# A change to a kernel

A Trainium2 kernel in raw Bass. Each change is traced through the code before it is run; then its result is given, and at the end why.

## The inputs

From the reference program:

~~~python
D_MODEL = 1024
BATCH = 1
SEQ = 1024
DEPTH = 1
DEC_BATCH = 8
DEC_SEQ = 1
PAST_LEN = 1024
PAGE_SIZE = 128
DA_HEADS = 4
DA_QK_DIM = 64
DA_V_DIM = 2 * DA_QK_DIM
FX_HEADS = 8
FX_DIM = 64
DA_Q_COLS = DA_HEADS * 2 * DA_QK_DIM
DA_K_COLS = DA_HEADS * 2 * DA_QK_DIM
DA_V_COLS = DA_HEADS * DA_V_DIM
FX_COLS = FX_HEADS * FX_DIM
D_IN = DA_Q_COLS + DA_K_COLS + DA_V_COLS + 3 * FX_COLS + FX_HEADS
MIX_WIDTH = DA_HEADS * DA_V_DIM + FX_HEADS * FX_DIM
D_FF = 2816
CONV_W = 3
ROPE_THETA = 10000.0
Q_BLOCK = 128
NORM_EPS = 1e-6
kernel_name = "hymba_diff_fox_convffn_step"
_drawn_inputs = setup_inputs
def setup_inputs(seed: int = 0) -> dict:
    key = jax.random.key(seed)
    ks = iter(jax.random.split(key, 40))
    f32 = jnp.float32
    nrm = lambda shape, s=1.0: jax.random.normal(next(ks), shape, f32) * s
    n_pages = PAST_LEN // PAGE_SIZE
    n_pool = (DEC_BATCH * n_pages * 5) // 4
    perm = jax.random.permutation(next(ks), n_pool)[:DEC_BATCH * n_pages]
    page_table = perm.reshape(DEC_BATCH, n_pages).astype(jnp.int32)
    return {
        "x_prompt": nrm((BATCH, SEQ, D_MODEL)),
        "x_sample": nrm((DEC_BATCH, DEC_SEQ, D_MODEL)),
        "cache_diff_k": nrm((DEPTH, n_pool, PAGE_SIZE, DA_HEADS, 2 * DA_QK_DIM)),
        "cache_diff_v": nrm((DEPTH, n_pool, PAGE_SIZE, DA_HEADS, DA_V_DIM)),
        "cache_fox_k": nrm((DEPTH, n_pool, PAGE_SIZE, FX_HEADS, FX_DIM)),
        "cache_fox_v": nrm((DEPTH, n_pool, PAGE_SIZE, FX_HEADS, FX_DIM)),
        "cache_fox_logf": jax.nn.log_sigmoid(3.0 + nrm((DEPTH, n_pool, PAGE_SIZE, FX_HEADS))),
        "state_ffn_conv": nrm((DEPTH, DEC_BATCH, CONV_W - 1, D_FF)),
        "page_table": page_table,
        "attn_pre_g": 1.0 + nrm((DEPTH, D_MODEL), 0.02),
        "w_in": nrm((DEPTH, D_MODEL, D_IN), D_MODEL ** -0.5),
        "b_f": 3.0 + nrm((DEPTH, FX_HEADS), 0.1),
        "lam_q1": nrm((DEPTH, DA_QK_DIM), 0.1),
        "lam_k1": nrm((DEPTH, DA_QK_DIM), 0.1),
        "lam_q2": nrm((DEPTH, DA_QK_DIM), 0.1),
        "lam_k2": nrm((DEPTH, DA_QK_DIM), 0.1),
        "subln_g": 1.0 + nrm((DEPTH, DA_V_DIM), 0.02),
        "w_o": nrm((DEPTH, MIX_WIDTH, D_MODEL), MIX_WIDTH ** -0.5),
        "attn_post_g": 1.0 + nrm((DEPTH, D_MODEL), 0.02),
        "ffn_pre_g": 1.0 + nrm((DEPTH, D_MODEL), 0.02),
        "w_gate": nrm((DEPTH, D_MODEL, D_FF), D_MODEL ** -0.5),
        "w_up": nrm((DEPTH, D_MODEL, D_FF), D_MODEL ** -0.5),
        "conv_w": nrm((DEPTH, CONV_W, D_FF), CONV_W ** -0.5),
        "conv_b": nrm((DEPTH, D_FF), 0.02),
        "w_down": nrm((DEPTH, D_FF, D_MODEL), D_FF ** -0.5),
        "ffn_post_g": 1.0 + nrm((DEPTH, D_MODEL), 0.02),
    }
def setup_inputs(seed=0):
    import zlib
    import numpy as np
    out = dict(_drawn_inputs(seed))
    spreads = {}
    factors = {'lam_q2': 8.0,
     'subln_g': 3.59,
     'attn_post_g': 3.51,
     'ffn_pre_g': 2.781,
     'conv_b': 5.025,
     'ffn_post_g': 16.997,
     'cache_fox_logf': 2.99}
    for name, (base, spread) in spreads.items():
        noise = np.random.default_rng([zlib.crc32(name.encode()), seed]).standard_normal(out[name].shape)
        drawn = base * np.exp(spread * noise) if base else spread * noise
        out[name] = __import__('jax').numpy.asarray(drawn.astype(out[name].dtype))
    for name, factor in factors.items():
        out[name] = (out[name] * factor).astype(out[name].dtype)
    return out
~~~

## The kernel

This version passes the check below. Parts that the changes do not touch are left out, as marked.

~~~python
import math
from contextlib import ExitStack
import numpy as np
import concourse.bass as bass
from concourse import mybir
F32 = mybir.dt.float32
F32R = mybir.dt.float32r
BF16 = mybir.dt.bfloat16
I32 = mybir.dt.int32
ALU = mybir.AluOpType
ACT = mybir.ActivationFunctionType
AX = mybir.AxisListType.X
P = 128
D = 1024
KC = D // P
SEQ = 1024
NT = SEQ // P
DB = 8
TOK = SEQ + DB
THIRD = TOK // 3
PAGES = 8
PAST = PAGES * P
NPOOL = DB * PAGES * 5 // 4
MAPS = 8
HD = 64
GRP = MAPS * HD
FF = 2816
FC = FF // P
EPS = 1e-6
LAM_INIT = 0.8 - 0.6 * math.exp(0.0)
SCALE = HD ** -0.5
NEG = -1e37
THETA = 10000.0
# ... lines 34 to 40 stand in the diff
C_END = C_SELH + MAPS * P
def shape_constants():
    c = np.zeros((P, C_END), np.float32)
    i = np.arange(P)
    c[:, C_ID:C_ID + P] = np.eye(P)
    c[:, C_MASK:C_MASK + P] = np.where(i[None, :] <= i[:, None], 0.0, NEG)
    c[:, C_SUFFIX:C_SUFFIX + P] = i[:, None] > i[None, :]
    c[:, C_ONES:C_ONES + P] = 1.0
    col = np.arange(GRP)
    m = i % MAPS
    diff = i < HD
# ... lines 52 to 56 left out
    half = HD // 2
    inv = np.float32(THETA) ** (-np.arange(half, dtype=np.float32) / np.float32(half))
    for t in range(NT + 1):
        pos = (t * P + i if t < NT else np.full(P, PAST)).astype(np.float32)
        ang = (pos[:, None] * inv[None, :]).astype(np.float32).astype(np.float64)
        at = C_ROPE + t * P
# ... lines 63 to 65 left out
    for h in range(MAPS):
        c[h, C_SELH + h * P:C_SELH + (h + 1) * P] = 1.0
        c[LO_ROW + h, C_SELH + h * P:C_SELH + (h + 1) * P] = 1.0
# ... lines 69 to 72 left out
    def at(self, off, name, cols, dt=F32):
        assert off + (2 if dt == BF16 else 4) * cols <= 212800, (name, off + 4 * cols)
        key = (off, name, cols, dt)
        if key not in self.made:
            self.made[key] = self._make(off, name, cols, dt)
        return self.made[key]
# ... lines 79 to 81 left out
def view(tensor, **dims):
    names = list(dims)
    return tensor[:, :].rearrange("p (%s) -> p %s" % (" ".join(names), " ".join(names)),
                             **{n: dims[n] for n in names[:-1]})
HT_BYTES = 4 * KC * TOK
R_HI, R_LO = 0, HT_BYTES
R_ID = 2 * HT_BYTES + 512
R_SMALL = R_ID + 512
R_F = R_SMALL + 256
R_PT = R_F + 864
R_OS = R_SMALL + 1408
R_FREE = R_OS + 4 * D
R_LF = R_OS + 1024
R_OT = 4 * (12 * SEQ + 4 * SEQ)
R_WO = R_FREE + 4 * NT * D
R_ZS = R_FREE + 4 * (4 * KC * GRP + 6 * GRP + 6 * GRP + (NT + 1) * P + KC * P)
R_SCORES = R_ZS + 4 * (6 * GRP + 8 * GRP)
def project(nc, io, place):
    ht_hi = view(place.at(R_HI, "ht_hi", KC * TOK, F32R), k=KC, t=TOK)
    ht_lo = view(place.at(R_LO, "ht_lo", KC * TOK, F32R), k=KC, t=TOK)
    ht_hi_f = ht_hi.bitcast(F32)
    ident = place.at(R_ID, "ident", P)
    o = R_FREE
    w_hi = view(place.at(o, "w_hi", 2 * KC * GRP, F32R), s=2, k=KC, n=GRP); o += 8 * KC * GRP
    w_lo = view(place.at(o, "w_lo", 2 * KC * GRP, F32R), s=2, k=KC, n=GRP); o += 8 * KC * GRP
    RAW = 3
    raw = view(place.at(o, "w_raw", RAW * 2 * GRP), s=RAW, k=2, n=GRP); o += 4 * RAW * 2 * GRP
    zst = view(place.at(o, "z_stage", 2 * GRP), s=2, n=GRP); o += 8 * GRP
    zraw = view(place.at(o, "z_raw", 2 * GRP), s=2, n=GRP); o += 8 * GRP
    tmp = view(place.at(o, "rope_tmp", 2 * GRP), s=2, n=GRP); o += 8 * GRP
    rope = view(place.at(o, "rope", (NT + 1) * P), t=NT + 1, n=P); o += 4 * (NT + 1) * P
    hsp = view(place.at(o, "h_sample", KC * P, F32R), k=KC, m=P); o += 4 * KC * P
    assert o == R_ZS
# ... lines 115 to 123 stand in the diff
    small = place.at(R_SMALL, "small", 64)
    ssq, ms, rstd, expo, b_f = (small[:, 9 * n:9 * n + 9] for n in range(5))
    b_f = b_f[:, 0:MAPS]
    f_sb = place.at(R_F, "f_tmp", 3 * (NT + 1) * MAPS)
    junk = scores
    ptab = io["pt_sb"]
    HALF = GRP // 2
# ... lines 131 to 137 stand in the diff
    z_done, z_copy = map(sem, ["z_done", "z_copy"])
    stored = [sem("stored0"), sem("stored1")]
    zs_stored, qs_stored = map(sem, ["zs_stored", "qs_stored"])
    qbc_in = [sem("qbc_in0"), sem("qbc_in1")]
    kp_in = [sem(f"kp_in{s}") for s in range(KP)]
# ... lines 143 to 152 stand in the diff
    is_rope = lambda i, t: ORDER[i] in (QA, KA)
    uses_zraw = lambda i, t: is_rope(i, t) or t == NT
    zr_count = [0]
    for i, t in steps:
# ... lines 157 to 197 stand in the diff
            def load_page(g):
                b, n = divmod(g, PAGES)
                if n == 0:
                    if b >= 2:
                        sp.wait_ge(mult_done, (b - 1) * PAGES)
                    sp.dma_start(qbc[:, b % 2, :], io["qs_dram"][b:b + 1, :].to_broadcast([P, 2 * GRP])).then_inc(qbc_in[b % 2], 16)
                if g >= KP:
                    sp.wait_ge(red_done, g - KP + 1)
                page = sp.value_load(ptab[0:1, g:g + 1], min_val=0, max_val=NPOOL - 1)
                for kind, cache in enumerate((io["c_dk"], io["c_fk"])):
                    sp.dma_start(kpage[:, g % KP, kind * GRP:(kind + 1) * GRP],
                                 cache[bass.ds(page * P, P), :]).then_inc(kp_in[g % KP], 16)
            sp.wait_ge(consts_in, 64)
            q = 16
            for i, t in steps[PG0 * NS:]:
                while q < 24 and ((q - RAW) // 4 - 1, (q - RAW) % 4) < (i, t):
                    load_w(q)
                    q += 1
                for g in pages_at.get((i, t), []):
                    load_page(g)
            sp.wait_ge(lf_in, 16 * DB * PAGES)
            sp.wait_ge(f_stored, 32)
            sp.wait_ge(zs_stored, 16 * 4)
        @block.gpsimd
# ... lines 222 to 228 stand in the diff
                pool.tensor_scalar(ms[0:n, t:t + 1], ssq[0:n, t:t + 1], 1.0 / D, EPS, ALU.mult, ALU.add).then_inc(ms_done, 1)
                pool.wait_ge(ms_done, t + 1)
                pool.tensor_tensor(rstd[0:n, t:t + 1], ms[0:n, t:t + 1], expo[0:n, t:t + 1], ALU.pow).then_inc(rstd_done, 1)
            pool.wait_ge(consts_in, 64)
            with pool.Fori(0, DB * PAGES) as g:
                page = pool.value_load(ptab[0:1, bass.ds(g, 1)], min_val=0, max_val=NPOOL - 1)
                pool.dma_start(lf[:, bass.ds(g, 1), :], io["c_lf"][bass.ds(page * P, P), :].rearrange("p (a h) -> p a h", a=1)).then_inc(lf_in, 16)
            for g in range(DB * PAGES):
                b = g // PAGES
                if g % PAGES == 0:
                    pool.wait_ge(qbc_in[b % 2], 16 * (b // 2 + 1))
                pool.wait_ge(kp_in[g % KP], 32 * (g // KP + 1))
                pool.tensor_tensor(kpage[:, g % KP, :], kpage[:, g % KP, :], qbc[:, b % 2, :], ALU.mult).then_inc(mult_done, 1)
        @block.scalar
# ... lines 243 to 252 stand in the diff
                    act.wait_ge(tr_done, 2 * t + half + 1)
                    src = PS[:, 4 + 2 * (t % 2) + half, 0:4 * n].rearrange("p (k n) -> p k n", n=n)
                    dst = (ht_hi[:, 4 * half:4 * half + 4, t * P:t * P + n] if t < NT else
# ... lines 256 to 261 stand in the diff
                act.wait_ge(raw_in[q % RAW], 16 * (q // RAW + 1))
# ... lines 263 to 279 stand in the diff
                act.wait_ge(proj_done, j + 1)
                bank = PS[:, j % 4, :]
                slot = (i * NT + t) % 2
                if uses_zraw(i, t) and zr_count[j - 1] and j >= 2:
                    act.wait_ge(z_done, zr_count[j - 1])
                if t == NT:
                    act.activation(zraw[0:DB, j % 2, :], bank[LO_ROW:LO_ROW + DB, :], ACT.Copy).then_inc(evac, 1)
                elif is_rope(i, t):
                    act.activation(zraw[:, j % 2, :], bank, ACT.Copy).then_inc(evac, 1)
                else:
                    act.wait_ge(stored[slot], 16 * ((i * NT + t) // 2))
                    act.activation(zst[:, slot, :], bank, ACT.Copy).then_inc(evac, 1)
# ... lines 292 to 294 left out
                if t < NT:
                    def pending(i=i, t=t, j=j, slot=slot, blk=blk):
                        if is_rope(i, t):
                            act.wait_ge(z_done, zr_count[j + 1])
                        else:
                            act.wait_ge(evac, j + 1)
                        dst = (io["q_dram"][t * P:(t + 1) * P, (blk == QF) * GRP:(blk == QF) * GRP + GRP]
                               if blk in (QA, QF) else out_of[blk][t * P:(t + 1) * P, :])
                        act.dma_start(dst, zst[:, slot, :]).then_inc(stored[slot], 16)
                elif blk in outs_of:
                    def pending(i=i, blk=blk):
                        act.wait_ge(z_done, zr_count[(i + 1) * NS])
                        act.dma_start(outs_of[blk], zs[0:DB, blk, :]).then_inc(zs_stored, 16)
                if i < 5 and t < 4:
                    w_split(4 * (i + 1) + t)
                if (i, t) == (5, 1):
                    act.wait_ge(f_step, 3)
                    act.activation(f_sb[:, 72:144], f_sb[:, 72:144], ACT.Exp).then_inc(f_step, 1)
                    act.wait_ge(f_step, 4)
                    act.activation(f_sb[:, 144:216], f_sb[:, 72:144], ACT.Ln, bias=1.0).then_inc(f_step, 1)
                if (i, t) == (5, 3):
                    act.wait_ge(f_step, 6)
                    act.dma_start(io["o_flf"].rearrange("(t p) h -> p t h", p=P),
                                  f_sb[:, 0:64].rearrange("p (t h) -> p t h", h=MAPS)).then_inc(f_stored, 16)
                    act.dma_start(io["o_sflf"], f_sb[0:DB, 64:72]).then_inc(f_stored, 16)
            pending()
            for s in range(2):
                act.wait_ge(stored[s], 16 * 6 * NT // 2)
# ... lines 323 to 354 stand in the diff
                sl = (slice(None), i % 2, slice(2 * pair, 2 * pair + 2), slice(None))
                dve.tensor_tensor(w_lo[sl], raw[:, q % RAW, :, :], w_hi[sl].bitcast(F32), ALU.subtract).then_inc(w_lo_done, 1)
            for q in range(4):
                w_split(q)
            rs = 0
            fs = 0
            for j, (i, t) in enumerate(steps):
                blk = ORDER[i]
                n = P if t < NT else DB
                if i < 5 and t < 4:
                    w_split(4 * (i + 1) + t)
                if uses_zraw(i, t):
                    dve.wait_ge(evac, j + 1)
                    if zr_count[j]:
                        dve.wait_ge(z_done, zr_count[j])
                    src = zraw[0:n, j % 2, :]
                    if t == NT:
                        ins = dve.tensor_tensor(zs[0:DB, blk, :], PS[0:DB, j % 4, :], src, ALU.add)
                        if is_rope(i, t):
# ... lines 374 to 376 left out
                            src = zs[0:DB, blk, :]
                        else:
                            ins.then_inc(z_done, 1)
                    if is_rope(i, t):
                        xv = src.rearrange("p (m h c) -> p m h c", m=MAPS, h=2)
                        cos = rope[0:n, t:t + 1, 0:HD].to_broadcast([n, MAPS, HD])
                        sin = rope[0:n, t:t + 1, HD:2 * HD].to_broadcast([n, MAPS, HD])
                        t1 = tmp[0:n, 0, :].rearrange("p (m c) -> p m c", c=HD)
                        t2 = tmp[0:n, 1, :].rearrange("p (m h c) -> p m h c", m=MAPS, h=2)
                        dve.tensor_tensor(t1, src.rearrange("p (m c) -> p m c", c=HD), cos, ALU.mult).then_inc(rope_step, 1)
                        dve.tensor_tensor(t2[:, :, 0, :], xv[:, :, 1, :], sin[:, :, 0:HD // 2], ALU.mult).then_inc(rope_step, 1)
                        dve.tensor_tensor(t2[:, :, 1, :], xv[:, :, 0, :], sin[:, :, HD // 2:HD], ALU.mult).then_inc(rope_step, 1)
                        rs += 3
                        dve.wait_ge(rope_step, rs)
                        if t < NT:
                            slot = (i * NT + t) % 2
                            if i * NT + t >= 2:
                                dve.wait_ge(stored[slot], 16 * ((i * NT + t) // 2))
                            dst = zst[:, slot, :]
                        else:
                            dst = src
                        last = dve.tensor_tensor(dst, tmp[0:n, 0, :], tmp[0:n, 1, :], ALU.add)
# ... lines 399 to 409 stand in the diff
                                      ALU.add).then_inc(f_step, 1)
                    dve.wait_ge(f_step, 2)
                    dve.scalar_tensor_tensor(f_sb[:, 72:144], f_sb[:, 0:72], -1.0, f_sb[:, 0:72], ALU.mult, ALU.min).then_inc(f_step, 1)
                if (i, t) == (5, 2):
                    dve.wait_ge(f_step, 5)
                    dve.scalar_tensor_tensor(f_sb[:, 0:72], f_sb[:, 0:72], 0.0, f_sb[:, 144:216], ALU.min, ALU.subtract).then_inc(f_step, 1)
                for g in pages_at.get((i, t), []):
                    dve.wait_ge(mult_done, g + 1)
                    dve.tensor_reduce(scores[:, :].rearrange("p (k g m) -> p k g m", k=2, m=MAPS)[:, :, g, :], kpage[:, g % KP, :].rearrange("p (k m c) -> p k m c", k=2, c=HD),
                                      AX, ALU.add).then_inc(red_done, 1)
        @block.tensor
        def _(pe):
            pe.wait_ge(consts_in, 64)
            for t in range(NS):
                n = P if t < NT else DB
                pe.wait_ge(xn_done, t + 1)
                for half in range(2):
                    if t >= 2:
# ... lines 428 to 445 stand in the diff
                if j >= 4:
                    pe.wait_ge(evac, j - 3)
                    if zr_count[j - 3]:
                        pe.wait_ge(z_done, zr_count[j - 3])
                parts = ([(ht_hi, w_hi), (ht_hi, w_lo), (ht_lo, w_hi)] if t < NT else [(hsp, w_hi), (hsp, w_lo)])
                for k in range(KC):
                    for n, (a, w) in enumerate(parts):
                        at = a[:, k, t * P:(t + 1) * P] if t < NT else a[:, k, :]
# ... lines 454 to 459 stand in the diff
    scores = place.at(R_SCORES, "scores", 2 * DB * PAGES * MAPS)
    sc5 = scores[:, :].rearrange("p (k b n m) -> p k b n m", k=2, b=DB, m=MAPS)
    sck = scores[:, :].rearrange("p (k c) -> p k c", k=2)
    f_sb = place.at(R_F, "f_tmp", 3 * (NT + 1) * MAPS)
    lf = view(place.at(R_LF, "lf_pages", DB * PAGES * MAPS), b=DB, n=PAGES * MAPS)
    small = place.at(R_SMALL, "small", 64)
    o = R_FREE
    epad = view(place.at(o, "e_pad", 2 * DB * PAGES * HD), k=2, g=DB * PAGES, c=HD); o += 8 * DB * PAGES * HD
    VP = 6
    vpage = view(place.at(o, "v_page", VP * 2 * GRP), s=VP, n=2 * GRP); o += 8 * VP * GRP
    consts = place.at(o, "consts", C_ROPE - C_SUFFIX); o += 4 * (C_ROPE - C_SUFFIX)
    suffix, ones = consts[:, 0:P], consts[:, P:2 * P]
    hm = consts[:, C_HM - C_SUFFIX:C_HM - C_SUFFIX + GRP]
    selb = consts[:, C_SELB - C_SUFFIX:C_SELB - C_SUFFIX + DB]
    sgn = consts[:, C_SIGN - C_SUFFIX:C_SIGN - C_SUFFIX + 2]
# ... lines 475 to 486 left out
    PS = io["PS"]
# ... lines 488 to 490 left out
    sem = lambda n: io["ctx"].enter_context(nc.semaphore("d_" + n))
    consts_in, zeroed, v_step, fb_done, mt_done, nm_done, e_done, lc_done = map(
        sem, ["consts_in", "zeroed", "v_step", "fb_done", "mt_done", "nm_done", "e_done", "lc_done"])
    pads_ready, padded, sel_done, lam_step = map(sem, ["pads_ready", "padded", "sel_done", "lam_step"])
    vp_in = [sem(f"vp_in{s}") for s in range(VP)]
    v_used = sem("v_used")
    diag8 = ident[0:DB, 0:DB].rearrange("p (k b m) -> p k b m", k=1, m=1).to_broadcast([DB, 2, DB, MAPS])
    with nc.Block() as block:
        @block.sync
        def _(sp):
            sp.dma_start(consts[:, :], io["consts"][:, C_SUFFIX:C_ROPE]).then_inc(consts_in, 16)
            for n, name in enumerate(("lam_q1", "lam_k1", "lam_q2", "lam_k2")):
                sp.dma_start(lamv[:, n, :], io[name].to_broadcast([P, HD])).then_inc(consts_in, 16)
            for g in range(DB * PAGES):
# ... lines 505 to 507 left out
                for kind, cache in enumerate((io["c_dv"], io["c_fv"])):
# ... lines 509 to 511 left out
        def _(pool):
            pool.memset(epad[:, :, :, :], 0.0).then_inc(zeroed, 1)
        @block.scalar
        def _(act):
# ... lines 516 to 521 left out
            act.wait_ge(zeroed, 1)
            act.wait_ge(e_done, 2)
            for b in range(DB):
                act.activation(epad[:, 1, b * PAGES:(b + 1) * PAGES, b * MAPS:(b + 1) * MAPS], sc5[:, 1, b, :, :], ACT.Copy).then_inc(padded, 1)
        @block.vector
        def _(dve):
# ... lines 528 to 532 left out
            dve.wait_ge(consts_in, 80)
            step(dve.tensor_tensor(prod[0:DB, 0:GRP], zs[0:DB, QA, :], zs[0:DB, KA, :], ALU.mult))
            step(dve.tensor_tensor(prod[0:DB, GRP:], zs[0:DB, QF, :], zs[0:DB, KF, :], ALU.mult))
            step(dve.tensor_reduce(snew[0:DB, :], prod[0:DB, :].rearrange("p (m c) -> p m c", c=HD), AX, ALU.add))
            step(dve.scalar_tensor_tensor(npad[0:DB, :].rearrange("p (k b m) -> p k b m", k=2, b=DB)[:, 0],
                                          snew[0:DB, 0:MAPS].rearrange("p (b m) -> p b m", b=1).to_broadcast([DB, DB, MAPS]), SCALE,
                                          diag8[:, 0], ALU.mult, ALU.mult))
            step(dve.scalar_tensor_tensor(npad[0:DB, :].rearrange("p (k b m) -> p k b m", k=2, b=DB)[:, 1],
                                          snew[0:DB, MAPS:].rearrange("p (b m) -> p b m", b=1).to_broadcast([DB, DB, MAPS]), SCALE,
                                          diag8[:, 1], ALU.mult, ALU.mult))
            step(dve.tensor_tensor(lfpad[0:DB, :].rearrange("p (b m) -> p b m", b=DB),
                                   f_sb[0:DB, 64:72].rearrange("p (b m) -> p b m", b=1).to_broadcast([DB, DB, MAPS]),
# ... lines 545 to 549 left out
            dve.tensor_reduce(lsum, lamv[:, 4:6, :], AX, ALU.add).then_inc(lam_step, 1)
            dve.wait_ge(lam_step, 4)
            step(dve.tensor_scalar(lam, lsum[:, 0:1], lsum[:, 1:2], LAM_INIT, ALU.subtract, ALU.add))
# ... lines 553 to 555 left out
            step(dve.scalar_tensor_tensor(sck[:, 1, :], sck[:, 1, :], SCALE, FB, ALU.mult, ALU.add))
# ... lines 557 to 562 left out
            step(dve.tensor_scalar(diag[:, :], ident[:, :], mx, -1.0, ALU.mult, ALU.mult))
# ... lines 564 to 566 left out
            for k in range(2):
                nb = negm[:, :].rearrange("p (k b n m) -> p k b n m", k=2, b=DB, n=1)[:, k].to_broadcast([P, DB, PAGES, MAPS])
                step(dve.tensor_tensor(sc5[:, k], sc5[:, k], nb, ALU.add))
            assert count[0] == io["D_SUB"]
            step(dve.tensor_tensor(npad[0:DB, :], npad[0:DB, :], negm[0:DB, :], ALU.add))
# ... lines 572 to 579 left out
            dve.wait_ge(zeroed, 1)
            for b in range(DB):
                dve.tensor_copy(epad[:, 0, b * PAGES:(b + 1) * PAGES, b * MAPS:(b + 1) * MAPS], sc5[:, 0, b, :, :]).then_inc(padded, 1)
# ... lines 583 to 586 left out
            dve.wait_ge(v_used, DB * PAGES)
# ... lines 588 to 593 left out
        def _(pe):
            pe.wait_ge(consts_in, 80)
# ... lines 596 to 605 left out
            pe.transpose(MT[:, 0:P], m1[:, :], ident[:, :]).then_inc(mt_done, 1)
# ... lines 607 to 626 left out
def output_weights(place):
    parts = (("wo_raw", R_WO, F32), ("wo_hi", R_WO + 4 * KC * D, F32R), ("wo_lo", R_WO, F32R))
    return [view(place.at(at, name, KC * D, dt), k=KC, n=D) for name, at, dt in parts]
def attend(nc, io, place):
    ident = place.at(R_ID, "ident", P)
    small = place.at(R_SMALL, "small", 64)
    neg_lam = small[:, 50:51]
    f_sb = place.at(R_F, "f_tmp", 3 * (NT + 1) * MAPS)
# ... lines 635 to 662 left out
    PS = io["PS"]
    sem = lambda n: io["ctx"].enter_context(nc.semaphore("b_" + n))
    load_in = [sem("load_in0"), sem("load_in1")]
    consts_in, consts_done, ones_done, lft_done, cb_step = map(sem, ["consts_in", "consts_done", "ones_done", "lft_done", "cb_step"])
    t_done, t_hi, t_lo, v_hi_done, v_ready = map(sem, ["t_done", "t_hi", "t_lo", "v_hi_done", "v_ready"])
    zero_done, pv_copy, ot_done = map(sem, ["zero_done", "pv_copy", "ot_done"])
    wo_in = sem("wo_in")
    qk_done, max_step, max_done, exp_done, a_step, a_ready, pv_done, o_done = map(
        sem, ["qk_done", "max_step", "max_done", "exp_done", "a_step", "a_ready", "pv_done", "o_done"])
# ... lines 672 to 700 left out
    with nc.Block() as block:
        @block.sync
        def _(sp):
            sp.dma_start(craw, io["consts"][:, C_ID:C_ID + 2 * P]).then_inc(consts_in, 16)
            sp.dma_start(selraw, io["consts"][:, C_SELH:C_SELH + MAPS * P]).then_inc(consts_in, 16)
            for u in range(UNITS):
# ... lines 707 to 710 left out
                for m in range(2):
                    for twice in range(2):
                        for dst, src, c in ((kd, k, kc), (qd, q, qc)):
                            sp.dma_start(dst[:, u % 2, m, :, twice * HD:(twice + 1) * HD],
                                         src[:, c + m * HD:c + (m + 1) * HD].rearrange("(t p) c -> p t c", p=P)).then_inc(load_in[u % 2], 16)
# ... lines 716 to 721 left out
        def _(pool):
            pool.memset(cb[:, :].bitcast(F32), 0.0).then_inc(ones_done, 1)
            pool.memset(ones, 1.0).then_inc(ones_done, 1)
            for G in range(NJ // 2):
# ... lines 726 to 737 left out
                pool.tensor_tensor(vl[:, u % 2, :, :], vr[:, u % 2, :, :], vh[:, u % 2, :, :].bitcast(F32), ALU.subtract).then_inc(v_ready, 1)
# ... lines 739 to 742 left out
        def _(act):
            b = 0
            act.wait_ge(consts_in, 32)
            act.activation(cid[:, :], craw[:, 0:P], ACT.Copy).then_inc(consts_done, 1)
            act.activation(cmask[:, :], craw[:, P:2 * P], ACT.Copy).then_inc(consts_done, 1)
            act.activation(selh[:, :, :], selraw.rearrange("p (h n) -> p h n", n=P), ACT.Copy).then_inc(consts_done, 1)
            def prep_hi(n, u):
# ... lines 750 to 753 left out
                act.activation(hi_dst(n, u), PS[:, 4 + b % 3, :], ACT.Copy).then_inc(t_hi, 1)
                b += 1
            def v_hi(u):
# ... lines 757 to 759 left out
                act.activation(vh[:, u % 2, :, :], vr[:, u % 2, :, :], ACT.Copy).then_inc(v_hi_done, 1)
            def evac(G):
# ... lines 762 to 765 left out
                act.activation(ot[0:w, :, :].rearrange("p q n -> p (q n)"), PS[0:w, 7, 0:2 * P], ACT.Copy).then_inc(pv_copy, 1)
# ... lines 767 to 769 left out
            for J in range(NJ + 3):
                if J < NJ and prep_at(J) is not None:
                    prep_hi(prep_at(J), jobs[J][0] + 1)
                if 1 <= J <= NJ:
                    G, half = divmod(J - 1, 2)
                    for c, nblk in blocks_of(jobs[J - 1][1]):
# ... lines 776 to 778 left out
                        act.activation(ath[:, G % 2, c:c + nblk, half * P:(half + 1) * P],
                                       PS[:, 4 + b % 3, 0:nblk * P].rearrange("p (k q) -> p k q", q=P), ACT.Copy).then_inc(t_hi, 1)
                        b += 1
                if J < NJ:
                    u, t, maps = jobs[J]
                    for m in maps:
# ... lines 785 to 792 left out
                        act.activation(probs[:, 2 * (J % 2) + k, 0:n], PS[:, 2 * (M % 2):2 * (M % 2) + 2, :].rearrange("p b c -> p (b c)")[:, 0:n],
                                       ACT.Exp, bias=stat[:, J % 8, k:k + 1], scale=SCALE,
                                       accum_out=stat[:, J % 8, 2 + k:3 + k]).then_inc(exp_done, 1)
# ... lines 796 to 800 left out
        def _(dve):
# ... lines 802 to 814 left out
            def prep_lo(n, u):
# ... lines 816 to 818 left out
                src, cols = PS[:, 4 + b % 3, :], slice(half * 512, (half + 1) * 512)
                if kind == 0:
                    dst = ks[HD:, u % 2, m, cols]
                    dve.tensor_tensor(dst, src[HD:, :], dst.bitcast(F32), ALU.subtract).then_inc(t_lo, 1)
                else:
                    dve.tensor_tensor(ql[:, u % 2, m, cols], src, qh[:, u % 2, m, cols].bitcast(F32), ALU.subtract).then_inc(t_lo, 1)
# ... lines 825 to 835 left out
            for J in range(NJ + 4):
                if 1 <= J <= NJ and jobs[J - 1][0] < 4:
# ... lines 838 to 845 left out
                    dve.scalar_tensor_tensor(asum[:, (J - 1) % 2, 0:n], probs[:, p0 + 1, 0:n], st[:, 6:7], probs[:, p0, 0:n],
                                             ALU.mult, ALU.add).then_inc(a_ready, 1)
# ... lines 848 to 862 left out
                if 1 <= J <= NJ:
                    for c, nblk in blocks_of(jobs[J - 1][1]):
                        dve.wait_ge(t_hi, b + 1)
                        G, half = divmod(J - 1, 2)
                        sl = (slice(None), G % 2, slice(c, c + nblk), slice(half * P, (half + 1) * P))
                        dve.tensor_tensor(atl[sl], PS[:, 4 + b % 3, 0:nblk * P].rearrange("p (k q) -> p k q", q=P), ath[sl].bitcast(F32),
                                          ALU.subtract).then_inc(t_lo, 1)
# ... lines 870 to 876 left out
        def _(pe):
# ... lines 878 to 920 left out
            def turn(J):
# ... lines 922 to 927 left out
                src = asum[:, J % 2, :] if u < 4 else probs[:, 2 * (J % 2), :]
# ... lines 929 to 969 left out
def merge(nc, io, place):
    ident = place.at(R_ID, "ident", P)
    ht_hi = view(place.at(R_HI, "ht_hi", KC * TOK, F32R), k=KC, t=TOK)
    ht_lo = view(place.at(R_LO, "ht_lo", KC * TOK, F32R), k=KC, t=TOK)
# ... lines 974 to 981 left out
    junk = view(place.at(o, "squares", 2 * D), s=2, n=D); o += 8 * D
# ... lines 983 to 987 left out
    PS = io["PS"]
    sem = lambda n: io["ctx"].enter_context(nc.semaphore("c_" + n))
    consts_in, consts_done, zeroed, w_hi_done, w_lo_done = map(sem, ["consts_in", "consts_done", "zeroed", "w_hi_done", "w_lo_done"])
    x_in = [sem("x_in0"), sem("x_in1")]
    x2_stored = [sem("x2_stored0"), sem("x2_stored1")]
    a_sq, a_rstd, a_norm, pool_step, t_done, t_hi, t_lo, b_done = map(
        sem, ["a_sq", "a_rstd", "a_norm", "pool_step", "t_done", "t_hi", "t_lo", "b_done"])
    y_sq, y_rstd, y_scaled, x2_done, x2_sq, x2_rstd, h_done = map(
        sem, ["y_sq", "y_rstd", "y_scaled", "x2_done", "x2_sq", "x2_rstd", "h_done"])
    NS = NT + 1
# ... lines 998 to 1009 left out
    with nc.Block() as block:
        @block.sync
        def _(sp):
            sp.dma_start(g_sub[:, :], io["subln_g"].to_broadcast([P, P])).then_inc(consts_in, 16)
            sp.dma_start(g_post[:, :], io["attn_post_g"].to_broadcast([P, D])).then_inc(consts_in, 16)
            sp.dma_start(g_pre[:, :], io["ffn_pre_g"].to_broadcast([P, D])).then_inc(consts_in, 16)
            for t in range(NS + 1):
                if t < NS:
                    if t >= 2:
                        sp.wait_ge(x2_done, t - 1)
                    src = io["x"][t * P:(t + 1) * P, :] if t < NT else io["xs"]
                    sp.dma_start(xr[0:rows(t), t % 2, :], src).then_inc(x_in[t % 2], 16)
# ... lines 1022 to 1028 left out
        def _(pool):
            n_step = 0
            def rstd(t, cs, width, done):
                nonlocal n_step
                n = rows(t)
                pool.tensor_scalar(st[0:n, 1, cs], st[0:n, 0, cs], 1.0 / width, EPS, ALU.mult, ALU.add).then_inc(pool_step, 1)
# ... lines 1035 to 1037 left out
            pool.memset(st[:, 3, :], -0.5).then_inc(zeroed, 1)
            pool.wait_ge(zeroed, 1)
# ... lines 1040 to 1052 left out
        def _(act):
            b = 0
            def hi(t):
                nonlocal b
                n = rows(t)
                for half in range(2):
                    act.wait_ge(t_done, b + 1)
                    src = PS[:, 4 + b % 4, 0:4 * n].rearrange("p (k n) -> p k n", n=n)
                    act.activation(ht_hi[:, 4 * half:4 * half + 4, t * P:t * P + n], src, ACT.Copy).then_inc(t_hi, 1)
                    b += 1
            def a_squares(v):
                n = rows(v)
                for k in range(4):
# ... lines 1066 to 1070 left out
                    act.activation(junk[0:n, 1, 0:P], attn(v)[:, k * P:(k + 1) * P], ACT.Square, accum_out=st[0:n, 0, c:c + 1]).then_inc(a_sq, 1)
            for v in range(2):
                a_squares(v)
            for k in range(KC):
                act.activation(w_hi[:, k, :], w_raw[:, k, :], ACT.Copy).then_inc(w_hi_done, 1)
# ... lines 1076 to 1078 left out
            for t in range(NS + 1):
                u = t - 1
                if u >= 0:
# ... lines 1082 to 1087 left out
                    act.activation(junk[0:n, 0, :], y_of(u), ACT.Square, accum_out=st[0:n, 0, Y + u % 2:Y + u % 2 + 1]).then_inc(y_sq, 1)
                if t + 1 < NS:
                    hi(t + 1)
                if u >= 0:
# ... lines 1092 to 1097 left out
                    act.activation(junk[0:n, 0, :], x2[0:n, u % 2, :], ACT.Square, accum_out=st[0:n, 0, X + u % 2:X + u % 2 + 1]).then_inc(x2_sq, 1)
                    hi(u)
        @block.vector
        def _(dve):
            b = 0
            def lo(t):
                nonlocal b
                n = rows(t)
                for half in range(2):
                    dve.wait_ge(t_hi, b + 1)
                    src = PS[:, 4 + b % 4, 0:4 * n].rearrange("p (k n) -> p k n", n=n)
                    sl = (slice(None), slice(4 * half, 4 * half + 4), slice(t * P, t * P + n))
                    dve.tensor_tensor(ht_lo[sl], src, ht_hi[sl].bitcast(F32), ALU.subtract).then_inc(t_lo, 1)
# ... lines 1111 to 1118 left out
            dve.wait_ge(consts_in, 48)
# ... lines 1120 to 1122 left out
            for k in range(KC):
                dve.wait_ge(w_hi_done, k + 1)
                dve.tensor_tensor(w_lo[:, k, :], w_raw[:, k, :], w_hi[:, k, :].bitcast(F32), ALU.subtract).then_inc(w_lo_done, 1)
# ... lines 1126 to 1128 left out
            for t in range(NS + 1):
# ... lines 1130 to 1134 left out
                if u >= 0:
# ... lines 1136 to 1143 left out
                    dve.wait_ge(x_in[u % 2], 16 * (u // 2 + 1))
                    dve.tensor_tensor(row, row, xr[0:m, u % 2, :], ALU.add).then_inc(x2_done, 1)
# ... lines 1146 to 1185 left out
def ffn(nc, io, place):
    ident = place.at(R_ID, "ident", P)
    ht_hi = view(place.at(R_HI, "ht_hi", KC * TOK, F32R), k=KC, t=TOK)
    ht_lo = view(place.at(R_LO, "ht_lo", KC * TOK, F32R), k=KC, t=TOK)
# ... lines 1190 to 1220 left out
    PS = io["PS"]
    sem = lambda n: io["ctx"].enter_context(nc.semaphore("e_" + n))
    raw_in, wd_in, x2_in, stored = [[sem(f"{n}{s}") for s in range(2)] for n in ("raw_in", "wd_in", "x2_in", "stored")]
    rows_ready, cst_t, cst_done, zeroed, gu_hi, gu_lo, wdh, wdl = map(
        sem, ["rows_ready", "cst_t", "cst_done", "zeroed", "gu_hi", "gu_lo", "wdh", "wdl"])
    gate_done, up_done, g_evac, c_init, conv_step, conv_done, gelu_done, mul_done, a_hi_done, a_lo_done, tail_done = map(
        sem, ["gate_done", "up_done", "g_evac", "c_init", "conv_step", "conv_done", "gelu_done", "mul_done", "a_hi_done", "a_lo_done", "tail_done"])
# ... lines 1228 to 1232 left out
    NS = NT + 1
# ... lines 1234 to 1240 left out
    with nc.Block() as block:
# ... lines 1242 to 1284 left out
        def _(pool):
# ... lines 1286 to 1293 left out
            for f in range(FC + 2):
# ... lines 1295 to 1297 left out
                for q in down_halves(f):
                    pool.wait_ge(wdh, q + 1)
                    sl = (slice(None), q // 2 % 2, slice(q % 2 * 512, q % 2 * 512 + 512))
# ... lines 1301 to 1365 left out
        def _(dve):
            def sums(g):
                for n in range(PER):
# ... lines 1369 to 1373 left out
                    dst, src = acc[:, d, i * THIRD:(i + 1) * THIRD], PS[:, 6 + k % 2, 0:THIRD]
# ... lines 1375 to 1493 left out
def build(nc, io):
    with ExitStack() as ctx:
        io["ctx"] = ctx
        place = Place(nc, 16544)
        io["PS"] = ctx.enter_context(nc.psum_tensor("PS", [P, 8, 512], F32))
# ... lines 1499 to 1502 left out
        io.update(D_PADS=6, D_M1=12, D_DIAG=15, D_SUB=18, D_PN=20, D_L=24, D_GATED=28)
# ... lines 1504 to 1506 left out
def kernel(**inputs):
# ... lines 1508 to 1510 left out
    arrays, io = {}, {}
# ... lines 1512 to 1514 left out
        io[name] = nc.dram_tensor(f"in_{name}", a.shape, mybir.dt.from_np(a.dtype), kind="ExternalInput").ap()
    consts = shape_constants()
    arrays["in_consts"] = consts
    io["consts"] = nc.dram_tensor("in_consts", consts.shape, F32, kind="ExternalInput").ap()
    for short, name in _ALIAS.items():
        io[short] = io[name]
    for name, _ in _OUTS:
        io[name] = nc.dram_tensor(f"out_{name}", _FLAT[name], F32, kind="ExternalOutput").ap()
# ... lines 1523 to 1525 left out
~~~

## The check

Each version is built for the chip and then run in the instruction-level simulator with its race detector on. The run must end, and the outputs must be finite and agree with the reference within bounds. A version can fail by a data race, a semaphore race, a deadlock, NaN or inf, wrong values, a read of memory that it has not written, or a refusal by the build. The simulator fills memory that was never written with NaN and refuses most reads of bytes that still belong to an earlier tile. The race detector takes semaphore waits and drains, with what follows from them, as order. Queue order serves between TensorE's matmuls and transposes, except in the row-tile case below; on another engine it does not order a compute instruction's write after an earlier compute instruction's read, whatever the distance. It also counts as data races, when nothing orders them, two engines on one PSUM bank and 32-partition quadrant, reads included; two matmuls from different row tiles of one tiling mode into one bank and quadrant; and two Pool instructions in which different Q7 cores both read or both write the same 16 partitions, the cores being counted from each operand's start partition. A wait on an engine's compute instruction covers its earlier compute instructions. Most reads of SBUF or PSUM bytes last written under another tensor's name are refused, padding included.

## Change 1, to the kernel above

~~~diff
--- before.py
+++ after.py
@@ -34,7 +34,7 @@
 LO_ROW = 32
 QA, KA, QF, KF, VA, VF = range(6)
 BLOCK_COL = {QA: 0, KA: 512, VA: 1024, QF: 1536, KF: 2048, VF: 2560}
-ORDER = [QA, KA, QF, KF, VA, VF]
+ORDER = [QA, QF, KA, KF, VA, VF]
 F_COL = 3072
 C_ID, C_MASK, C_SUFFIX, C_ONES, C_HM, C_SELB, C_SIGN, C_ROPE, C_SELH = (
     0, 128, 256, 384, 512, 1024, 1032, 1040, 1040 + 9 * P)
@@ -115,9 +115,10 @@
     zs = view(place.at(o, "z_sample", 6 * GRP), g=6, n=GRP); o += 4 * 6 * GRP
     KP = 4
     kpage = view(place.at(o, "k_page", KP * 2 * GRP), s=KP, n=2 * GRP)
-    x_sb = view(place.at(o, "x", 2 * D), s=2, n=D)
-    xn = place.at(o + 8 * D, "xn", D)
-    g_bc = place.at(o + 12 * D, "g_bc", D); o += 4 * KP * 2 * GRP
+    XS = 3
+    x_sb = view(place.at(o, "x", XS * D), s=XS, n=D)
+    xn = view(place.at(o + 12 * D, "xn", 2 * D), s=2, n=D)
+    g_bc = place.at(o + 20 * D, "g_bc", D); o += 4 * KP * 2 * GRP
     assert o == R_SCORES
     scores = place.at(o, "scores", DB * PAGES * 16); o += 4 * DB * PAGES * 16
     qbc = view(place.at(o, "q_bc", 2 * 2 * GRP), s=2, n=2 * GRP); o += 16 * GRP
@@ -131,7 +132,7 @@
     w_v = io["w_in"].rearrange("(k p) n -> p k n", p=P)
     sem = lambda n: io["ctx"].enter_context(nc.semaphore("a_" + n))
     consts_in, ssq_done, ms_done, rstd_done = map(sem, ["consts_in", "ssq_done", "ms_done", "rstd_done"])
-    x_in = [sem("x_in0"), sem("x_in1")]
+    x_in = [sem(f"x_in{s}") for s in range(XS)]
     xn_done, tr_done, hi_done, lo_done = map(sem, ["xn_done", "tr_done", "hi_done", "lo_done"])
     raw_in = [sem(f"raw_in{s}") for s in range(RAW)]
     w_hi_done, w_lo_done, proj_done, evac, rope_step = map(sem, ["w_hi_done", "w_lo_done", "proj_done", "evac", "rope_step"])
@@ -143,10 +144,12 @@
     mult_done, red_done, zeroed = map(sem, ["mult_done", "red_done", "zeroed"])
     lf_in = sem("lf_in")
     lf = view(place.at(R_LF, "lf_pages", DB * PAGES * MAPS), g=DB * PAGES, h=MAPS)
+    f_prod, ft_done = map(sem, ["f_prod", "ft_done"])
     f_in, wf_done, f_done, f_step, f_stored = map(sem, ["f_in", "wf_done", "f_done", "f_step", "f_stored"])
     PS = io["PS"]
     wf_hi = w_hi[:, 1, 0, 0:KC * MAPS].rearrange("p (k n) -> p k n", n=MAPS)
     wf_lo = w_lo[:, 1, 0, 0:KC * MAPS].rearrange("p (k n) -> p k n", n=MAPS)
+    ft = qbc[0:MAPS, :, :].rearrange("p s n -> p (s n)")[:, 0:TOK]
     wf_raw = tmp[:, 0, 0:KC * MAPS].rearrange("p (k n) -> p k n", n=MAPS)
     NS = NT + 1
     steps = [(i, t) for i in range(6) for t in range(NS)]
@@ -157,41 +160,42 @@
         zr_count.append(zr_count[-1] + uses_zraw(i, t))
     out_of = {KA: io["o_dk"], VA: io["o_dv"], KF: io["o_fk"], VF: io["o_fv"]}
     outs_of = {KA: io["o_sdk"], VA: io["o_sdv"], KF: io["o_sfk"], VF: io["o_sfv"]}
-    PG0 = 3
+    PG0 = 2
     pages_at = {}
-    per = (DB * PAGES + 3 * NS - 1) // (3 * NS)
+    per = -(-DB * PAGES // ((6 - PG0) * NS))
     for n in range(DB * PAGES):
         pages_at.setdefault((PG0 + n // per // NS, n // per % NS), []).append(n)
     with nc.Block() as block:
         @block.sync
         def _(sp):
+            def load_x(t):
+                if t >= XS:
+                    sp.wait_ge(xn_done, t - XS + 1)
+                n = P if t < NT else DB
+                src = io["x"][t * P:t * P + P, :] if t < NT else io["xs"]
+                sp.dma_start(x_sb[0:n, t % XS, :], src).then_inc(x_in[t % XS], 16)
+            load_x(0)
+            sp.dma_start(g_bc[:, :], io["attn_pre_g"].to_broadcast([P, D])).then_inc(consts_in, 16)
             sp.dma_start(ident[:, :], io["consts"][:, C_ID:C_ID + P]).then_inc(consts_in, 16)
-            sp.dma_start(rope[:, :, :], io["consts"][:, C_ROPE:C_SELH].rearrange("p (t n) -> p t n", n=P)).then_inc(consts_in, 16)
-            sp.dma_start(g_bc[:, :], io["attn_pre_g"].to_broadcast([P, D])).then_inc(consts_in, 16)
+            load_x(1)
+            load_x(2)
             sp.dma_start(wf_raw, w_v[:, :, F_COL:F_COL + MAPS]).then_inc(f_in, 16)
             sp.dma_start(b_f, io["b_f"].to_broadcast([P, MAPS])).then_inc(f_in, 16)
             sp.dma_start(ptab[0:1, :], io["page_table"]).then_inc(consts_in, 16)
-            def load_x(t):
-                if t >= 2:
-                    sp.wait_ge(xn_done, t - 1)
-                n = P if t < NT else DB
-                src = io["x"][t * P:t * P + P, :] if t < NT else io["xs"]
-                sp.dma_start(x_sb[0:n, t % 2, :], src).then_inc(x_in[t % 2], 16)
+            sp.dma_start(rope[:, :, :], io["consts"][:, C_ROPE:C_SELH].rearrange("p (t n) -> p t n", n=P)).then_inc(consts_in, 16)
             def load_w(q):
                 i, pair = divmod(q, 4)
                 if q >= RAW:
                     sp.wait_ge(w_lo_done, q - RAW + 1)
                 c = BLOCK_COL[ORDER[i]]
                 sp.dma_start(raw[:, q % RAW, :, :], w_v[:, 2 * pair:2 * pair + 2, c:c + GRP]).then_inc(raw_in[q % RAW], 16)
-            load_x(0)
-            load_x(1)
-            for q in range(RAW):
-                load_w(q)
-            for t in range(2, NS):
+            for t in range(XS, NS):
                 load_x(t)
+                if t < 2 * XS:
+                    load_w(t - XS)
             for q in range(RAW, 16):
                 load_w(q)
-            sp.wait_ge(z_done, zr_count[3 * NS])
+            sp.wait_ge(z_done, zr_count[PG0 * NS])
             for n, g in enumerate((QA, QF)):
                 sp.dma_start(io["qs_dram"][:, n * GRP:n * GRP + GRP], zs[0:DB, g, :]).then_inc(qs_stored, 16)
             sp.wait_ge(qs_stored, 32)
@@ -222,7 +226,8 @@
         def _(pool):
             pool.memset(expo, -0.5).then_inc(zeroed, 1)
             pool.memset(hsp.bitcast(F32), 0.0).then_inc(zeroed, 1)
-            pool.wait_ge(zeroed, 2)
+            pool.memset(f_sb[:, 208:216], 0.0).then_inc(zeroed, 1)
+            pool.wait_ge(zeroed, 1)
             for t in range(NS):
                 n = P if t < NT else DB
                 pool.wait_ge(ssq_done, t + 1)
@@ -243,10 +248,10 @@
         def _(act):
             def square(t):
                 n = P if t < NT else DB
-                act.wait_ge(x_in[t % 2], 16 * (t // 2 + 1))
+                act.wait_ge(x_in[t % XS], 16 * (t // XS + 1))
                 if t:
                     act.wait_ge(ssq_done, t)
-                act.activation(junk[0:n, :], x_sb[0:n, t % 2, :], ACT.Square, accum_out=ssq[0:n, t:t + 1]).then_inc(ssq_done, 1)
+                act.activation(junk[0:n, :], x_sb[0:n, t % XS, :], ACT.Square, accum_out=ssq[0:n, t:t + 1]).then_inc(ssq_done, 1)
             def hi_part(t):
                 n = P if t < NT else DB
                 for half in range(2):
@@ -256,6 +261,7 @@
                            hsp[:, 4 * half:4 * half + 4, 0:n])
                     if t == NT:
                         act.wait_ge(zeroed, 2)
+                        act.activation(ht_hi[:, 4 * half:4 * half + 4, SEQ:], src, ACT.Copy).then_inc(hi_done, 1)
                     act.activation(dst, src, ACT.Copy).then_inc(hi_done, 1)
             def w_split(q):
                 i, pair = divmod(q, 4)
@@ -263,17 +269,22 @@
                 if i >= 2:
                     act.wait_ge(proj_done, NS * (i - 1))
                 if i == 1:
-                    act.wait_ge(f_done, 1)
+                    act.wait_ge(f_prod, 1)
                 act.activation(w_hi[:, i % 2, 2 * pair:2 * pair + 2, :], raw[:, q % RAW, :, :], ACT.Copy).then_inc(w_hi_done, 1)
+            square(0)
+            square(1)
             act.wait_ge(f_in, 32)
             act.activation(wf_hi, wf_raw, ACT.Copy).then_inc(wf_done, 1)
-            square(0)
-            for t in range(1, NS):
+            for t in range(2, NS):
                 square(t)
-                hi_part(t - 1)
+                hi_part(t - 2)
+                if 4 <= t < 4 + RAW:
+                    w_split(t - 4)
+            hi_part(NT - 1)
             hi_part(NT)
-            for q in range(4):
-                w_split(q)
+            w_split(3)
+            act.wait_ge(f_prod, 1)
+            act.activation(ft.rearrange("p (i n) -> p i n", n=THIRD), PS[0:MAPS, 4:7, 0:THIRD], ACT.Copy).then_inc(ft_done, 1)
             pending = None
             for j, (i, t) in enumerate(steps):
                 blk = ORDER[i]
@@ -323,32 +334,35 @@
         @block.vector
         def _(dve):
             dve.wait_ge(consts_in, 64)
-            dve.wait_ge(f_in, 32)
-            dve.wait_ge(wf_done, 1)
-            dve.tensor_tensor(wf_lo, wf_raw, wf_hi.bitcast(F32), ALU.subtract).then_inc(wf_done, 1)
             def lo_part(t):
                 n = P if t < NT else DB
                 for half in range(2):
-                    dve.wait_ge(hi_done, 2 * t + half + 1)
+                    dve.wait_ge(hi_done, 2 * t + half + 1 if t < NT else 2 * (t + half + 1))
                     src = PS[:, 4 + 2 * (t % 2) + half, 0:4 * n].rearrange("p (k n) -> p k n", n=n)
                     sl = slice(4 * half, 4 * half + 4)
                     if t < NT:
                         hi, dst = ht_hi_f[:, sl, t * P:t * P + n], ht_lo[:, sl, t * P:t * P + n]
                     else:
                         hi, dst = hsp[:, sl, 0:n].bitcast(F32), hsp[:, sl, LO_ROW:LO_ROW + n]
+                    if t == NT:
+                        dve.tensor_tensor(ht_lo[:, sl, SEQ:], src, ht_hi_f[:, sl, SEQ:], ALU.subtract)
                     dve.tensor_tensor(dst, src, hi, ALU.subtract).then_inc(lo_done, 1)
             def norm(t):
                 n = P if t < NT else DB
                 dve.wait_ge(rstd_done, t + 1)
-                if t:
-                    dve.wait_ge(tr_done, 2 * t)
-                dve.scalar_tensor_tensor(xn[0:n, :], x_sb[0:n, t % 2, :], rstd[0:n, t:t + 1], g_bc[0:n, :],
+                if t >= 2:
+                    dve.wait_ge(tr_done, 2 * t - 2)
+                dve.scalar_tensor_tensor(xn[0:n, t % 2, :], x_sb[0:n, t % XS, :], rstd[0:n, t:t + 1], g_bc[0:n, :],
                                          ALU.mult, ALU.mult).then_inc(xn_done, 1)
             norm(0)
-            for t in range(1, NS):
+            norm(1)
+            for t in range(2, NS):
                 norm(t)
-                lo_part(t - 1)
+                lo_part(t - 2)
+            lo_part(NT - 1)
             lo_part(NT)
+            dve.wait_ge(wf_done, 1)
+            dve.tensor_tensor(wf_lo, wf_raw, wf_hi.bitcast(F32), ALU.subtract).then_inc(wf_done, 1)
             def w_split(q):
                 i, pair = divmod(q, 4)
                 dve.wait_ge(w_hi_done, q + 1)
@@ -399,11 +413,10 @@
                         last.then_inc(z_done, 1)
                 if (i, t) == (0, NT):
                     dve.wait_ge(f_done, 1)
-                    dve.tensor_copy(f_sb[:, 144:216], PS[:, 4, 0:72]).then_inc(f_step, 1)
+                    dve.wait_ge(zeroed, 3)
+                    dve.tensor_copy(f_sb[:, 144:208], PS[:, 7, 0:64])
+                    dve.tensor_copy(f_sb[0:DB, 208:216], PS[0:DB, 7, 64:72]).then_inc(f_step, 1)
                     dve.wait_ge(f_step, 1)
-                    dve.tensor_tensor(f_sb[0:DB, 208:216], PS[LO_ROW:LO_ROW + DB, 4, 64:72],
-                                      f_sb[0:DB, 208:216], ALU.add).then_inc(wf_done, 1)
-                    dve.wait_ge(wf_done, 3)
                     dve.tensor_tensor(f_sb[:, 0:72].rearrange("p (t h) -> p t h", h=MAPS),
                                       f_sb[:, 144:216].rearrange("p (t h) -> p t h", h=MAPS),
                                       b_f.rearrange("p (a h) -> p a h", a=1).to_broadcast([P, NS, MAPS]),
@@ -428,18 +441,16 @@
                         pe.wait_ge(lo_done, 2 * (t - 2) + half + 1)
                     for k in range(4):
                         c = (4 * half + k) * P
-                        ins = pe.transpose(PS[:, 4 + 2 * (t % 2) + half, k * n:k * n + n], xn[0:n, c:c + P], ident[0:n, 0:n])
+                        ins = pe.transpose(PS[:, 4 + 2 * (t % 2) + half, k * n:k * n + n], xn[0:n, t % 2, c:c + P], ident[0:n, 0:n])
                     ins.then_inc(tr_done, 1)
             pe.wait_ge(lo_done, 2 * NS)
             pe.wait_ge(wf_done, 2)
-            for t in range(NS):
-                parts = ([(ht_hi, wf_hi), (ht_hi, wf_lo), (ht_lo, wf_hi)] if t < NT else [(hsp, wf_hi), (hsp, wf_lo)])
-                for n, (a, w) in enumerate(parts):
-                    for k in range(KC):
-                        at = a[:, k, t * P:(t + 1) * P] if t < NT else a[:, k, :]
-                        ins = pe.matmul(PS[:, 4, t * MAPS:(t + 1) * MAPS], at, w[:, k, :], start=(n == 0 and k == 0),
-                                        stop=(n == len(parts) - 1 and k == KC - 1))
-            ins.then_inc(f_done, 1)
+            for i in range(3):
+                for k in range(KC):
+                    for n, (w, a) in enumerate(((wf_hi, ht_hi), (wf_lo, ht_hi), (wf_hi, ht_lo))):
+                        ins = pe.matmul(PS[0:MAPS, 4 + i, 0:THIRD], w[:, k, :], a[:, k, i * THIRD:(i + 1) * THIRD],
+                                        start=(k == 0 and n == 0), stop=(k == KC - 1 and n == 2))
+            ins.then_inc(f_prod, 1)
             for j, (i, t) in enumerate(steps):
                 if t == 0:
                     pe.wait_ge(w_lo_done, 4 * (i + 1))
@@ -454,6 +465,12 @@
                         ins = pe.matmul(PS[:, j % 4, :], at, w[:, i % 2, k, :], start=(n == 0 and k == 0),
                                         stop=(n == len(parts) - 1 and k == KC - 1))
                 ins.then_inc(proj_done, 1)
+                if j == 1:
+                    pe.wait_ge(ft_done, 1)
+                    for u in range(NS):
+                        n = P if u < NT else DB
+                        ins = pe.transpose(PS[0:n, 7, u * MAPS:(u + 1) * MAPS], ft[:, u * P:u * P + n], ident[0:MAPS, 0:MAPS])
+                    ins.then_inc(f_done, 1)
 def decode(nc, io, place):
     ident = place.at(R_ID, "ident", P)
     zs = view(place.at(R_ZS, "z_sample", 6 * GRP), g=6, n=GRP)
~~~

### Trace

1. Diff in order.
- `ORDER` becomes QA, QF, KA, KF, VA, VF.
- `x_sb` has three slots. `xn` becomes two slots at `o + 12 * D`, and `g_bc` moves to `o + 20 * D`.
- `x_in` has three semaphores. `f_prod`, `ft_done` and the view `ft` over `qbc` are new.
- `PG0` is 2 and `per` is recomputed. The sync queue is reordered.
- Pool gains a memset of `f_sb[:, 208:216]`, and its wait drops to 1.
- Scalar: squares run two ahead, `ht_hi` gets its sample tail, three `w_split` calls are interleaved, and `ft` is copied from banks 4 to 6.
- Vector: norms run two ahead, `ht_lo` gets its tail, and the `wf_lo` step moves later.
- f gate: it reads bank 7. The PE products use banks 4 to 6 and the transposes go to bank 7.

2. `ORDER` and pages. `per` = -(-64 // 36) = 2, so pages 0,1 come at (2,0) and pages 62,63 at (5,4). QA and QF are blocks 0 and 1, so `zr_count[PG0 * NS]` = `zr_count[18]` covers both sample rows before `qs_dram` is stored. Could the sync queue stall? `load_w(15)` waits `w_lo_done` 13, which comes from `w_split(12)` at (2,0), ahead of the page wait of that step. In the later loop q = 16 has key (2,1), so it loads at (2,2) and waits 14, from `w_split(13)` at (2,1). Page 4 waits `red_done` 1. No cycle.

3. Addresses, counted from `o` at the start of `kpage`. `kpage` takes 4*4*1024 = 16384 bytes, so `scores` = [16384, 20480) and `qbc` = [20480, 28672). `x_sb` takes [0, 12288). `xn` takes 8192 bytes from 12288, so slot 0 is [12288, 16384) and slot 1 is [16384, 20480). `g_bc` takes [20480, 24576). Slot 1 of `xn` is therefore byte for byte `scores`. The old layout ended at 16384, short of `scores`. The unchanged line `junk = scores` keeps that area in use during the norms. Question: who writes it then, and is that ordered against `xn`?

4. Square of row tile t: `act.activation(junk[0:n, :], x_sb[0:n, t % XS, :], ACT.Square, ...)` writes 1024 fp32 columns, all of [16384, 20480). Before it stand `x_in[t % XS]` and `ssq_done` t only. Vector `norm(1)` writes `xn[0:n, 1, :]`, the same bytes, after `rstd_done` 2.
- `square(0)` and `square(1)`: `rstd_done` 2 follows `ssq_done` 2 through Pool, so both precede `norm(1)`.
- `square(2)`: it waits `x_in[2]` 16 and `ssq_done` 2. Before it the scalar queue has `f_in` 32 and the `wf_hi` copy. Neither waits on `norm(1)` or on a transpose. `load_x(2)` has no `xn_done` wait, since t < XS.
- `norm(1)`: it waits `rstd_done` 2 and, on its queue, the earlier `rstd_done` 1 and `consts_in` 64. None of these follows `ssq_done` 3.
Thus neither write is before the other by any semaphore: a write against a write between ScalarE and VectorE.

5. Do the transposes add an order? PE reads `xn[0:n, 1, ...]` of t = 1 after `xn_done` 2. `square(2)` precedes `hi_part(0)` on the scalar queue, so the `tr_done` 1 and 2 waits come after it. The read is unordered with `square(2)` as well. If the square lands between the norm and the transpose, PE reads squares written under the name `scores`.

6. A middle trip, t = 4. `square(4)` waits `x_in[1]` 32, whose `load_x(4)` waits `xn_done` 2. So `square(4)` follows `norm(1)`, but its scalar predecessors include `hi_part(1)`, after t = 1 is transposed. Against `norm(3)`: `rstd_done` 4 follows `ssq_done` 4 and not `ssq_done` 5, so `square(4)` and `norm(3)` are again unordered. `square(8)` against `norm(7)` has the same shape. The clash repeats.

7. `g_bc` against `qbc` and `ft`. `ft` is written after `f_prod`, which follows `lo_done` 18 and hence `norm(8)`, the last reader of `g_bc`. `ft` uses columns 0 to 1031 of 2048 on 8 partitions, and is written and read under `q_bc`. The broadcast into `qbc` comes after `z_done` 18 blocks in, past the f transposes at j = 1 and their consumer at (0,8). Ordered.

8. Counts for the sample tile. `hi_part(NT)` now gives two increments per half, so totals are 16 + 4 = 20. `lo_part(NT)` waits 2*(8+0+1) = 18 and 2*(8+1+1) = 20. `lo_done` still reaches 18, which PE waits for. The tails fill `ht_hi[..., SEQ:]` and `ht_lo[..., SEQ:]`, columns 1024 to 1031, before the third product, which reads 688 to 1031.

9. Banks. The f products write partitions 0 to 7 of banks 4, 5, 6 with 344 fp32 each, one bank apiece. All earlier readers finished by `lo_done` 18. Transposes into bank 7 wait for `ft_done`, and Vector reads it after `f_done`. Projection banks 0 to 3 are apart. Operand starts are partition 0, and both `ft` and `ident` are fp32 in SBUF.

10. Weights. `w_split(0..2)` on Scalar take raw slots 0 to 2, loaded at t = 3, 4, 5 of the sync loop. `load_w(3)` waits `w_lo_done` 1, from Vector after its norms, which need only the hi parts queued before `w_split(3)`. `w_split(4)` waits `f_prod` 1 before overwriting the `wf_hi` columns. This closes.

11. Pool. `expo` is the first memset, so `zeroed` 1 covers it. `hsp` users wait 2 and the f copy waits 3.

12. Forecast. The two-slot `xn` lands on `scores`, still the scratch of the squares. `square(2)` and `norm(1)` write the same 4096 bytes per partition with no semaphore path either way, on every schedule. The read of foreign bytes needs one particular interleaving and follows that unordered pair, so a data race should be reported first.

Verdict before the run: it fails with a data race (chance of passing: 3 in 100).

### Result

The version failed with a data race.

~~~text
RaceCondition: Single-core race (core 0)
WRITE(xn_15_64) without proper synchronization with prior op WRITE(scores_17_66) which is Activation instruction #4, but this WRITE is only synchronized with Activation instructions through #2.
Prior Instruction I-1533 : ACT Activation wait:S[a_ssq_done]>=2 out=[dt.float32@scores_17_66_set:[[1024, 128], [1, 1024]], dt.float32@small_19_68_set+2:[[64, 128], [1, 1]]] in=[dt.float32@x_14_63_set+2048:[[3072, 128], [1, 1024]], 0, 1, 0] func=ActivationFunctionType.Square  update:S[a_ssq_done]++1
Current Instruction I-1941 : DVE TensorScalarPtr wait:S[a_rstd_done]>=2 out=[dt.float32@xn_15_64_set+1024:[[2048, 128], [1, 1024]]] in=[dt.float32@x_14_63_set+1024:[[3072, 128], [1, 1024]], dt.float32@small_19_68_set+19:[[64, 128], [1, 1]], dt.float32@g_bc_16_65_set:[[1024, 128], [1, 1024]]] op0=AluOpType.mult reverse0=False op1=AluOpType.mult reverse1=False apply_transpose=False is_tensor_scalar_addr=False is_scalar_tensor_tensor=True is_tensor_tensor_scan=False negate_second_output=False  update:S[a_xn_done]++1
~~~

## Trying a fix

Trace step 4 found this fault: WRITE(scores_17_66) is `square(2)`, Activation instruction #4, and WRITE(xn_15_64) at element 1024 is `norm(1)`, synchronized only through #2. Step 3 gives the overlap. The squares need scratch bytes clear of `x_sb`, both `xn` slots and `g_bc`.

~~~diff
--- before.py
+++ after.py
@@ -127,5 +127,5 @@
     b_f = b_f[:, 0:MAPS]
     f_sb = place.at(R_F, "f_tmp", 3 * (NT + 1) * MAPS)
-    junk = scores
+    junk = place.at(o - 4 * D, "squares", D)
     ptab = io["pt_sb"]
     HALF = GRP // 2
~~~

After `qbc`, `o` stands 28672 bytes past `kpage`, so the squares take [24576, 28672), just behind `g_bc` and within space already counted. They overlap only `qbc`. The copy into `ft`, whose last eight columns reach there, follows `f_prod` and hence `ssq_done` 9; the broadcasts come later still. `scores` is first written after the transposes of `xn`. The remaining risk is a second fault that the race hid in the reworked gate or the left-out lines. Chance of passing: 87 in 100.

The patched version passed the check.

The pass confirms that moving the squares to their own bytes removes the reported race and that no second fault showed in the gate or the left-out lines; the patched version was not run on a chip. It cures the fault: the two writers no longer share bytes, and no wait is added. All three `x_sb` slots, both `xn` slots and the run-ahead stay. The printed code shows no other place to mend.

## Why change 1 failed

The deciding rule comes from the check's description: only semaphore waits, drains and what follows from them order two engines, so each write to a shared byte range needs such a path to every read or write of those bytes on another engine.

Before the change, `xn` ended 12288 bytes from the start of `kpage` and `g_bc` ended at 16384, where `scores` begins. Separate addresses protected both.

A chip can be harmed. The Trainium skill's architecture page calls unsynchronised access to one memory a real hazard, and a square landing between `norm(1)` and its transpose would feed squares to the projections (not run).

The trace in hindsight. The forecast of the trace was right, by the real cause. Steps 3 and 4 decided it: the byte sum, then `square(2)` against `norm(1)`.

Step 7 is false in "after `z_done` 18 blocks in": the wait is `zr_count[18]`, which is 18 steps or 2 blocks, and its value is 9 + 1 = 10.

Step 10 is false in "which need only the hi parts": the norms wait for `rstd_done` and `tr_done`, and the Vector queue also waits for `wf_done` 1 before its first split.

The pass of the patched version settles, for the simulator, the doubts on the three `x_sb` slots, page schedule, sample tail, bank 7 and Pool memsets. The later pairs of step 6 and the foreign read of step 5 were reported in no run.

To carry over. When a change moves or enlarges a buffer placed at a hand-computed offset, add up its end in bytes and look for aliases, such as a scratch name for a later tensor, of whatever lies there. Then check that each write of the shared bytes is ordered against every other engine's reads and writes of them, or give the buffers separate bytes.
